# A change to a kernel

A Trainium2 kernel in raw Bass. Each change is traced through the code before it is run; then its result is given, and at the end why.

## The inputs

From the reference program:

~~~python
D_MODEL = 1024
BATCH = 1
SEQ = 512
DEPTH = 2
GRID_W = 64
CTX_LEN = 256
N_MIXERS = 2
N_ATTN_LAYERS = (DEPTH + N_MIXERS - 1) // N_MIXERS
N_RET_LAYERS = DEPTH // N_MIXERS
HEAD_DIM = 64
N_HEADS = D_MODEL // HEAD_DIM
N_KV_HEADS = N_HEADS // 4
GQA_GROUP = N_HEADS // N_KV_HEADS
WINDOW = 128
ATTN_BLOCK = 128
ATTN_PROJ = (N_HEADS + 2 * N_KV_HEADS) * HEAD_DIM
RET_HEADS = D_MODEL // 256
RET_QK_DIM = D_MODEL // RET_HEADS
RET_V_DIM = 2 * D_MODEL // RET_HEADS
RET_VWIDTH = 2 * D_MODEL
RET_CHUNK = 128
RET_PROJ = 2 * D_MODEL + 2 * RET_VWIDTH
D_FF = -(-8 * D_MODEL // (3 * 256)) * 256
ROPE_BASE = 10000.0
EPS = 1e-6
NEG_INF = -1e30
HY_WIDTH = D_MODEL // 4
HY_GROUPS = 4
ATT_WIDTH = D_MODEL // 2
ATT_HEADS = 4
ATT_HEAD_DIM = ATT_WIDTH // (2 * ATT_HEADS)
POOL_WINDOWS = (2, 4, 8, 16)
POOL_WIDTH = D_MODEL - HY_WIDTH - ATT_WIDTH
POOL_GROUP = POOL_WIDTH // len(POOL_WINDOWS)
IN_WIDTH = 3 * HY_WIDTH + 3 * ATT_WIDTH + POOL_WIDTH
ROPE_THETA = 500000.0
def setup_inputs(seed=0):
    out = dict(first_inputs(seed))
    for name, value in second_inputs(seed + 1).items():
        if name != "x":
            out[name + "_2"] = value
    return out
def setup_inputs(seed=0):
    import zlib
    import numpy as np
    out = dict(_drawn_inputs(seed))
    spreads = {}
    factors = {'norm1_g': 4.291,
     'norm2_g': 4.164,
     'attn_q_norm': 8.0,
     'attn_k_norm': 8.0,
     'attn_sink': 8.0,
     'ret_gn_g': 6.874,
     'hy_conv_b_2': 3.981,
     'hy_fb1_2': 5.807,
     'hy_freq1_2': 5.002,
     'hy_fb2_2': 4.341,
     'hy_freq2_2': 5.056,
     'att_lq1_2': 8.0,
     'att_lk1_2': 4.78,
     'att_lk2_2': 9.41,
     'att_subln_g_2': 3.531,
     'pool_b_2': 7.455,
     'pool_scale_2': 3.926,
     'moe_bgc_2': 5.582,
     'moe_bgf_2': 28.236,
     'ple_bg_2': 27.55,
     'att_lq2_2': 3.278}
    for name, (base, spread) in spreads.items():
        noise = np.random.default_rng([zlib.crc32(name.encode()), seed]).standard_normal(out[name].shape)
        drawn = base * np.exp(spread * noise) if base else spread * noise
        out[name] = jnp.asarray(drawn.astype(out[name].dtype))
    for name, factor in factors.items():
        out[name] = (out[name] * factor).astype(out[name].dtype)
    return out
~~~

## The kernel

This version passes the check below. Parts that the changes do not touch are left out, as marked.

~~~python
import itertools
import math
from contextlib import ExitStack
import numpy as np
import concourse.bass as bass
from concourse import mybir
from concourse.alu_op_type import AluOpType as ALU
F32 = mybir.dt.float32
F32R = mybir.dt.float32r
ACT = mybir.ActivationFunctionType
AX = mybir.AxisListType
P = 128
D = 1024
S = 512
L = 256
# ... lines 16 to 54 left out
UNITS = _plan()
# ... lines 56 to 64 left out
    def then_inc(self, sem, by):
        return self
# ... lines 67 to 69 left out
        self.e, self.met, self.at = e, {}, ()
    def wait_ge(self, sem, value):
        if self.met.get(sem.name, 0) < value:
            self.met[sem.name] = value
            if self.e is not None:
                self.e.wait_ge(sem, value)
    def matmul(self, o, w, x, first, last):
        return NOTHING if self.e is None else self.e.matmul(o, w, x, start=first, stop=last)
    def transpose(self, o, x, ident):
        return NOTHING if self.e is None else self.e.transpose(o, x, ident)
    def activation(self, *a, **k):
        return NOTHING if self.e is None else self.e.activation(*a, **k)
# ... lines 82 to 104 left out
        return NOTHING if self.e is None else self.e.dma_start(o, i, cond=used)
# ... lines 106 to 117 left out
        return 0 if self.e is None else self.e.value_load(x, min_val=low, max_val=high)
# ... lines 119 to 123 left out
    def done(self, *events, by=1):
        self.n += by
        for event in events:
            self.table[event] = self.n
        return self.sem, by
    def mark(self, event):
        self.table[event] = self.n
    def at(self, event):
        return self.sem, self.value(event)
    def value(self, event):
        return self.table[event] if self.sure else self.table.get(event, 0)
    def now(self):
        return self.sem, self.n
class Ring:
    def __init__(self, aps):
        self.aps, self.n, self.place, self.back, self.before = aps, 0, {}, {}, ()
    def restart(self):
        self.n = 0
    def take(self, name):
        self.place[name] = self.n
        self.n += 1
        return self.of(name)
    def of(self, name):
        return self.aps[self.place.get(name, 0) % len(self.aps)]
    def empty(self, name):
        n = self.place[name] - len(self.aps)
        return self.back.get(n, ()) if n >= 0 else self.before
    def give(self, name, *counts):
        self.back[self.place.get(name, -1)] = counts
    def behind(self, name, q):
        return self.back.get(self.place[name] + 1 + q - len(self.aps), ())
def build(nc, io, out):
    ctx = ExitStack()
    with ctx:
# ... lines 158 to 180 left out
        IDT = sb("IDT", [P, P])
        MEAN = {n: sb(f"MEAN{n}", [P, P]) for n in (128, 512, 1024)}
        BD64 = sb("BD64", [P, P])
        SM = sb("SM", [P, 1100])
# ... lines 185 to 191 left out
        PS = ctx.enter_context(nc.psum_tensor("PS", [P, 8, 512], F32))
# ... lines 193 to 204 left out
        XP = [(0, 0, S), (1, S, L)]
        XO = XP[:1]
        pe_done, act_done, dve_done, pool_done = (signal("s_" + n) for n in ("pe", "act", "dve", "pool"))
# ... lines 208 to 214 left out
        bank = ring([PS[:, i, :] for i in range(8)])
        small = [0]
        def sm(n):
# ... lines 218 to 220 left out
            return SM[:, a:a + n]
# ... lines 222 to 226 left out
        EPS6, EPS5, ONE = sm(1), sm(1), sm(1)
        class Weights:
            def __init__(self):
# ... lines 230 to 237 left out
                for u, (name, i) in enumerate(UNITS):
# ... lines 239 to 244 left out
                    if not self.plain[u]:
                        if name.startswith("win") and i == 13:
                            p = 3
                        elif name == "ret" and i % 16 == 7:
# ... lines 249 to 283 left out
        def hi_upto(act, event, last=len(UNITS)):
            while W.high < len(UNITS):
                u = W.high
                if u > last or W.left_at(u) > pe_done.value(event):
# ... lines 288 to 296 left out
        def lo_upto(pool, event, last=len(UNITS)):
            while W.next_low < len(UNITS):
# ... lines 299 to 302 left out
                if u > last or W.left_at(u) > pe_done.value(event):
# ... lines 304 to 328 left out
        def take_bank(pe, name, n=512):
            o = bank.take(name)[:, 0:n]
            for count in bank.empty(name):
                pe.wait_ge(*count)
            return o
        def pe_project(pe, key, kt, parts, x, ready=None):
            outs = [take_bank(pe, key + (j,), n) for j, _, n in parts]
            for k in range(kt):
                w = next_block(pe)
                for j, _, n in parts:
                    if ready is not None:
                        for count in ready(k, j):
                            pe.wait_ge(*count)
# ... lines 342 to 345 left out
                for i, (o, (hi, lo)) in enumerate(zip(outs, xs)):
                    events = [key + (parts[i][0],)] if k == kt - 1 else []
                    events += left() if i == len(parts) - 1 else []
                    m = pe.matmul(o, w[1], hi, False, k == kt - 1)
                    if events:
                        m.then_inc(*pe_done.done(*events))
        def pe_project_pair(pe, keys, parts, ready):
            outs = [[take_bank(pe, key + (j,), n) for j, _, n in parts] for key in keys]
            assert W.b == UB
            us = []
            for i, k in itertools.product(range(len(parts)), range(8)):
                j = parts[i][0]
                for z, key in enumerate(keys):
# ... lines 359 to 361 left out
                    if z == 0:
                        for count in ready(k, j):
                            pe.wait_ge(*count)
                    events = [key + (j,), *([("unit", u)] if i == len(parts) - 1 else [])] if k == 7 else []
                    three(pe, outs[z][i], [x[:, k * P:(k + 1) * P] for x in unit], h_pair(k, j), k == 0, k == 7, events)
        def pe_outputs(pe, key, kt, parts, x, ready, order=None):
            order = order or range(kt)
            outs = [[take_bank(pe, key + (m, j), n) for j, _, n in parts] for m in range(2)]
            for k, m in itertools.product(range(kt), range(2)):
                w = next_block(pe)
                for j, _, n in parts:
                    for count in ready(order[k], j):
                        pe.wait_ge(*count)
# ... lines 375 to 378 left out
                for i, (o, (hi, lo)) in enumerate(zip(outs[m], xs)):
                    events = [key + (m, parts[i][0])] if k == kt - 1 else []
                    events += left() if i == len(parts) - 1 else []
                    t = pe.matmul(o, w[1], hi, False, k == kt - 1)
                    if events:
                        t.then_inc(*pe_done.done(*events))
            for m in range(2, 8):
                pe_project(pe, key + (m,), kt, parts, lambda k, j: x(order[k], j))
        def three(pe, o, w, x, first, last, events=()):
            pe.matmul(o, w[0], x[0], first, False)
            pe.matmul(o, w[0], x[1], False, False)
            m = pe.matmul(o, w[1], x[0], False, last)
            if events:
                m.then_inc(*pe_done.done(*events))
# ... lines 393 to 396 left out
        def pe_tokens(pe, key, tl, us):
            j, c = (0, tl * P) if tl < 4 else (1, (tl - 4) * P)
            o = take_bank(pe, key)
# ... lines 400 to 402 left out
        sq_ring = ring([scr(4), scr(5), scr(6)])
        ACC = {0: scr(8), 1: scr(7, L)}
        def act_square(act, s, k, j, n, x, *counts):
            q = sq_ring.take(("sq", s, k, j))[:, 0:n]
            for count in (*sq_ring.empty(("sq", s, k, j)), *counts):
                act.wait_ge(*count)
            act.activation(q, x, ACT.Square).then_inc(*act_done.done(("sq", s, k, j)))
        def dve_add(dve, s, k, j, n):
            if k in (0, 7):
                return
            a = ACC[j][:, 0:n]
            q = sq_ring.of(("sq", s, k, j))[:, 0:n]
            before = a if k > 1 else sq_ring.of(("sq", s, 0, j))[:, 0:n]
            dve.wait_ge(*act_done.at(("sq", s, k, j)))
            dve.wait_ge(*dve_done.now())
            dve.tensor_tensor(a, before, q, ALU.add).then_inc(*dve_done.done(("sum", s, k, j)))
            sq_ring.give(("sq", s, k, j), dve_done.now())
            if k == 1:
                sq_ring.give(("sq", s, 0, j), dve_done.now())
# ... lines 422 to 458 stand in the diff
            dve.wait_ge(*act_done.at(("hi", s, k, j)))
            dve.scalar_tensor_tensor(HS[j].lo[:, k, :], h, B[:, k:k + 1], HS[j].hf[:, k, :], ALU.add, ALU.subtract).then_inc(
                *dve_done.done(("lo", s, k, j)))
            h_ring.give(("h", s, k, j), dve_done.now())
        def act_norm(act, s, k, j, n, B):
            h = h_ring.of(("h", s, k, j))[:, 0:n]
            act.wait_ge(*dve_done.at(("h", s, k, j)))
            act.activation(HS[j].hi[:, k, :], h, ACT.Identity, bias=B[:, k:k + 1]).then_inc(*act_done.done(("hi", s, k, j)))
            if k % 2:
                act.wait_ge(*act_done.now())
                act.activation(h, h, ACT.Identity, bias=B[:, k:k + 1]).then_inc(*act_done.done(("hb", s, k, j)))
        def pool_norm(pool, s, k, j, n):
            if k % 2 == 0:
                return
            h = h_ring.of(("h", s, k, j))[:, 0:n]
            pool.wait_ge(*act_done.at(("hb", s, k, j)))
            pool.tensor_tensor(HS[j].lo[:, k, :], h, HS[j].hf[:, k, :], ALU.subtract).then_inc(
                *pool_done.done(("lo", s, k, j)))
            h_ring.give(("h", s, k, j), pool_done.now())
        def free_h(eng, s):
            eng.wait_ge(*pe_done.at(("h used", s)))
# ... lines 480 to 500 stand in the diff
                    for j, _, n in group if k % 2 else ():
                        dve_norm_lo(dve, s, k - 1, j, n, B[:, 8 * j:8 * j + 8])
        def rms_pool(pool, s, parts, before):
            free_h(pool, before)
            for group in rms_groups(s, parts):
                for k in range(8):
                    for j, _, n in group:
                        pool_norm(pool, s, k, j, n)
        def dve_residual(dve, s, m, parts, gate, before):
            for j, _, n in parts:
                dve.wait_ge(*pe_done.at((s, "out", m, j)))
                if before is not None:
                    dve.wait_ge(*dve_done.at(("x", before, j, m)))
# ... lines 514 to 537 left out
        cpad = [sm(128), SM[:, 512:640]]
# ... lines 539 to 541 left out
        def sp_ada(sp, a, b):
            for m in range(a, b):
                if m >= 40:
                    sp.wait_ge(*pe_done.at(("ada", m - 8)))
                elif m >= 32:
                    sp.wait_ge(*pe_done.at(("q", 7, 1)))
                elif m >= 19:
                    sp.wait_ge(*pe_done.at(("ada", m - 3)))
                elif m >= 12:
# ... lines 551 to 558 left out
            for c in range(4):
                t = pe.matmul(ada_sums(b)[32 * c:32 * c + 32, :], cact[k], ada_slot(m)[:, 256 * c:256 * c + 256], k == 0, k == 7)
            t.then_inc(*pe_done.done(("ada", m)))
        def pe_ada(pe):
            pe.wait_ge(*prm_in.at("all"))
            pe.wait_ge(*dve_done.at("constants"))
            pe.wait_ge(*act_done.at("cact"))
            for m in range(16):
                if m % 8 == 0:
                    take_bank(pe, ("ada", m // 8))
# ... lines 569 to 574 stand in the diff
        def pe_ada_turn(pe, b):
            if b < 2:
                take_bank(pe, ("adaT", b))
            if b == 3:
                pe.wait_ge(*dve_done.at(("ada", 2)))
            pe.wait_ge(*act_done.at(("ada", b)))
            for z in range(2):
                t = pe.transpose(ada_turned(b)[:, z * P:z * P + P], ada_row(b)[:, z * P:z * P + P], IDT[:, :])
            t.then_inc(*pe_done.done(("adaT", b)))
        def act_start(act):
            act.dma_start(PRM[:, :], io["prm"]).then_inc(*prm_in.done(by=16))
            act.dma_start(IDT[:, :], io["ident"]).then_inc(*prm_in.done("all", by=16))
# ... lines 587 to 592 left out
            act.activation(IDR[:, :], IDT[:, :], ACT.Copy).then_inc(*act_done.done("idr"))
# ... lines 594 to 598 left out
        def act_ada(act):
            act_start(act)
            for k in range(8):
                for j, _, n in XP:
                    act_square(act, "att", k, j, n, XS[j][:, k, :], x_in.at("x"))
            act_ada_row(act, 0)
            for j, _, n in XP:
                act_root(act, "att", j, n, EPS6)
# ... lines 607 to 611 left out
            for k in range(8):
                for j, _, n in XP:
                    act_norm(act, "att", k, j, n, B[:, 8 * j:8 * j + 8])
# ... lines 615 to 623 left out
        def dve_ada(dve):
            dve.memset(EPS6, 1e-6).then_inc(*dve_done.done())
            dve.memset(EPS5, 1e-5).then_inc(*dve_done.done())
            dve.memset(ONE, 1.0).then_inc(*dve_done.done())
            for n in MEAN:
                dve.memset(MEAN[n][:, :], 1.0 / n).then_inc(*dve_done.done())
# ... lines 630 to 636 left out
            for k in range(8):
                for j, _, n in XP:
                    dve_add(dve, "att", k, j, n)
            for j, _, n in XP:
                dve_root(dve, "att", j, n)
# ... lines 642 to 648 left out
            for k in range(8):
                for j, _, n in XP:
                    dve_norm(dve, "att", k, j, n, A[:, 8 * j:8 * j + 8], B[:, 8 * j:8 * j + 8])
                for j, _, n in XP if k % 2 else ():
                    dve_norm_lo(dve, "att", k - 1, j, n, B[:, 8 * j:8 * j + 8])
# ... lines 654 to 680 left out
        def pool_ada(pool):
            lo_upto(pool, "start", 1)
            for k in range(8):
                for j, _, n in XP:
                    pool_norm(pool, "att", k, j, n)
# ... lines 686 to 699 left out
        SIDE = SM[:, 640:832]
        sinkp, sink8 = sm(16), sm(16)
        mx, arg, es = (SM[:, c:c + 24] for c in (864, 888, 912))
        dmax = SM[:, 840:864]
        dmaxr = SM[:, 840:864].bitcast(F32R)
        ONER = WG[:, 0, 0:P]
        HEADS = [("k", m) for m in range(2)] + [("q", m) for m in range(8)]
        def hn(i, role, j):
            if role == "q1":
                v = fin(i)
            else:
                c = 768 * int(role == "rr")
# ... lines 712 to 720 left out
        def pe_head(pe, key, ks):
            if ks[0] == 0:
                for j, _, n in XP:
                    take_bank(pe, key + (j,), n)
            pe_project_to(pe, [bank.of(key + (j,))[:, 0:n] for j, _, n in XP], key, 8, XP, h_pair, h_ready("att"), ks)
        def pe_head_pair(pe, keys):
            outs = [[take_bank(pe, key + (j,), n) for j, _, n in XP] for key in keys]
            assert W.b == UB
            units = []
            for z, k in PAIR_ORDER:
# ... lines 731 to 734 left out
                for j, _, n in XP:
                    for count in h_ready("att")(k, j) if z == 0 else ():
                        pe.wait_ge(*count)
                for o, (j, _, n) in zip(outs[z], XP):
# ... lines 739 to 741 left out
                for o, (j, _, n) in zip(outs[z], XP):
# ... lines 743 to 747 left out
        def pe_project_to(pe, outs, key, kt, parts, x, ready, ks=None):
            for k in ks or range(kt):
                w = next_block(pe)
                for j, _, n in parts:
                    for count in ready(k, j):
                        pe.wait_ge(*count)
# ... lines 754 to 757 left out
                for i, (o, (j, _, n)) in enumerate(zip(outs, parts)):
                    hi, lo = x(k, j)
                    events = [key + (j,)] if k == kt - 1 else []
                    events += left() if i == len(parts) - 1 else []
                    t = pe.matmul(o, w[1], hi, False, k == kt - 1)
                    if events:
                        t.then_inc(*pe_done.done(*events))
# ... lines 765 to 772 left out
        def pe_head_mean(pe, key):
            i = HEADS.index(key)
            for j, _, n in XP:
                if i < 4:
                    take_bank(pe, ("hm", key, j), n)
                else:
# ... lines 779 to 784 left out
                    if i >= 6 and j == 0:
                        pe.wait_ge(*dve_done.at(("x", "att", i // 2 - 3, 1, 6)))
                pe.wait_ge(*act_done.at(("hsq", key, j)))
                pe.matmul(mean_bank(key, j), BD64[:, :], hn(i, "sq", j), True, True).then_inc(*pe_done.done(("hm", key, j)))
        def act_head(act, key):
            i = HEADS.index(key)
            for j, _, n in XP:
# ... lines 792 to 795 left out
                act.activation(hn(i, "sq", j), head_bank(key, j), ACT.Square).then_inc(*act_done.done(("hsq", key, j)))
        def act_head_root(act, key):
            i = HEADS.index(key)
            for j, _, n in XP:
                act.wait_ge(*pe_done.at(("hm", key, j)))
                act.activation(hn(i, "rr", j), mean_bank(key, j), ACT.Sqrt, bias=EPS6).then_inc(*act_done.done(("hrr", key, j)))
# ... lines 802 to 840 left out
        def dve_head(dve, key):
            i = HEADS.index(key)
            for j, _, n in XP:
# ... lines 844 to 848 left out
                elif i >= 6:
# ... lines 850 to 854 left out
        def dve_head_root(dve, key):
            i = HEADS.index(key)
            for j, _, n in XP:
                rr, q1 = hn(i, "rr", j), hn(i, "q1", j)
                dve.wait_ge(*act_done.at(("hrr", key, j)))
                dve.reciprocal(rr, rr).then_inc(*dve_done.done())
                dve.wait_ge(*dve_done.now())
                dve.tensor_tensor(q1, q1, rr, ALU.mult).then_inc(*dve_done.done(("head", key, j) if j else ("hqr", key)))
                if j == 0:
                    dve.wait_ge(*dve_done.now())
                    dve.stream_shuffle(hn(i, "sq", j), q1, SW16).then_inc(*dve_done.done(("hsw", key)))
        def pool_head(pool, key):
            i = HEADS.index(key)
            q1, sq = hn(i, "q1", 0), hn(i, "sq", 0)
# ... lines 869 to 871 left out
            pool.tensor_tensor(sq, sq, SIN, ALU.mult).then_inc(*pool_done.done())
            pool.wait_ge(*pool_done.now())
            pool.tensor_tensor(q1, q1, sq, ALU.add).then_inc(*pool_done.done(("head", key, 0)))
# ... lines 875 to 886 left out
        def pe_max(pe, g, it):
# ... lines 888 to 895 left out
            elif g:
# ... lines 897 to 909 left out
        def pe_scores(pe, g, t):
# ... lines 911 to 921 left out
            if masked(blk, kt) is not None:
                pe.matmul(o, MSR[:, masked(blk, kt), :], IDR[:, :].unsqueeze(1).to_broadcast([P, 4, P]), False, False)
            pe.matmul(o, KHH[:, g, c:c + P], QS[:, :, q:q + P], False, False)
            pe.matmul(o, KLL[:, g, c:c + P], QS[:, :, q:q + P], False, True).then_inc(*pe_done.done(("st", g, t)))
        def pe_values(pe, g, t):
# ... lines 927 to 933 left out
            elif jt == 0 and blk == 1 and g:
                pe.wait_ge(*dve_done.at(("x", "att", g - 1, 0, OUT_EARLY[g - 1] - 2)))
# ... lines 936 to 940 left out
        def pe_att(pe):
# ... lines 942 to 947 left out
            pe_head_mean(pe, ("k", 1))
            pe_head(pe, ("q", 1), range(3, 8))
            us = [next_unit(pe), next_unit(pe)]
            for tl in range(6):
                pe_tokens(pe, ("vt", tl), tl, us)
                if tl == 0:
                    pe_head_mean(pe, ("q", 1))
            pe_done.mark(("unit", W.u - 1))
            pe_done.mark(("unit", W.u))
# ... lines 957 to 963 stand in the diff
                for it in range(24):
                    pe_max(pe, g, it)
                    if 0 < g < 3 and it == 0:
                        pe_next_head(pe, g, 0, range(4, 8))
                    if (g, it) in ADA_AT:
                        pe_ada_pair(pe, ADA_AT[g, it])
                    if (g, it) in ADA_TURN_AT:
                        pe_ada_turn(pe, ADA_TURN_AT[g, it])
                    if g == 0 and 4 <= it < 20 and it % 2:
# ... lines 973 to 990 left out
            pe_done.mark(("h used", "att"))
# ... lines 992 to 996 left out
        def pe_ada_pair(pe, m):
            if m == 24:
                pe.wait_ge(*act_done.at(("ada", 2)))
            elif m == 32:
# ... lines 1001 to 1003 left out
            elif m == 40:
                for j in range(2):
                    pe.wait_ge(*dve_done.at(("x", "att", 2, j, 2)))
            pe_ada_tile(pe, m)
            pe_ada_tile(pe, m + 1)
        def pe_next_head(pe, g, m, ks):
            key = ("q", 2 * g + 2 + m)
            if ks[0] == 0 and (g or m):
                for j in range(2):
                    pe.wait_ge(*dve_done.at(("hq1", ("q", 2 * g + 1 + m), j)))
                    if m and g:
                        pe.wait_ge(*dve_done.at(("x", "att", g - 1, j, 7)))
                pe.wait_ge(*act_done.at(("hrr", ("q", 2 * g + 1 + m), 1)))
            pe_project_to(pe, [PS[:, 6, :], PS[:, 7, 0:L]], key, 8, XP, h_pair, h_ready("att"), ks)
# ... lines 1018 to 1023 left out
        def pe_att_out(pe, g, m):
            a, b = out_banks(g, m)
            if (g, m) in OUT_LATE:
# ... lines 1027 to 1031 left out
                for j in range(2):
                    pe.wait_ge(*dve_done.at(("x", "att", *((2, j, 3) if n < 3 else (OUT_LATE[n - 3][0], j, OUT_LATE[n - 3][1])))))
            elif m == 0:
                pe.wait_ge(*dve_done.at(("sv", g, 5)))
                pe.wait_ge(*act_done.at(("hrr", ("q", 2 * g + 3), 0)))
            elif m == 1:
# ... lines 1038 to 1042 left out
            else:
                for j in range(2):
                    pe.wait_ge(*dve_done.at(("x", "att", g, j, m - 2)))
            pe_project_to(pe, [PS[:, a, :], PS[:, b, 0:L]], ("att", "out", g, m), 2, XP, lambda k, j: OP[g][j].pair(k),
# ... lines 1047 to 1049 left out
        def act_att(act):
# ... lines 1051 to 1053 left out
            act.activation(ONER, SM[:, 960:1088], ACT.Copy).then_inc(*act_done.done("masks"))
            def values(tl):
                hi_upto(act, ("vt", tl), UNITS.index(("att", 7)))
# ... lines 1057 to 1079 left out
            for g in range(4):
                if 0 < g < 3:
                    act_head(act, ("q", 2 * g + 2))
                for blk in range(6):
# ... lines 1084 to 1086 left out
                    if g and blk == 3:
                        hi_upto(act, ("att", "out", g - 1, 3, 1))
                if 0 < g < 3:
                    hi_upto(act, ("att", "out", g - 1, 7, 1))
# ... lines 1091 to 1113 left out
            act_table(act, ACT.Sqrt)
            for g, m in OUT_LATE:
                hi_upto(act, ("att", "out", g, m, 1))
                for j, _, n in XP if g == 3 else ():
                    act_square(act, "ff0", m, j, n, XS[j][:, m, :], dve_done.at(("x", "att", 3, j, m)))
# ... lines 1119 to 1141 left out
        def dve_att(dve):
            dve.memset(SM[:, 960:1088], 1.0).then_inc(*dve_done.done())
# ... lines 1144 to 1215 left out
        def dve_att_out(dve, g, m):
            for j, _, n in XP:
                key = ("att", "out", g, m, j)
                dve.wait_ge(*pe_done.at(key))
                if g:
                    dve.wait_ge(*dve_done.at(("x", "att", g - 1, j, m)))
# ... lines 1222 to 1224 left out
        def pool_diagonals(pool, g, blk):
# ... lines 1226 to 1231 left out
            pool.tensor_tensor(DG[blk % 2].rearrange("p (h q) -> p h q", h=4), eye,
                               dmax[:, c:c + 4].unsqueeze(2).to_broadcast([P, 4, P]), ALU.mult).then_inc(
                *pool_done.done(("dg", g, blk)))
        def pool_sink(pool, g, blk):
# ... lines 1236 to 1241 left out
            pool.tensor_tensor(ESD[n % 2].rearrange("p (h q) -> p h q", h=4), eye,
                               es[:, c:c + 4].unsqueeze(2).to_broadcast([P, 4, P]), ALU.mult).then_inc(
# ... lines 1244 to 1310 left out
        def act_ff(act, s, i, parts, before, following, square):
            rms_act(act, s, parts, AB[i][1][1], before)
            act_table(act, ACT.Silu)
            for c, nf in enumerate(CHUNKS):
                for f in range(nf):
# ... lines 1316 to 1320 left out
                    for j, _, n in parts:
                        hi_upto(act, (s, "gate", c, f, j))
                        v = act_ring.take((s, c, f, j))[:, 0:n]
                        for count in act_ring.empty((s, c, f, j)):
                            act.wait_ge(*count)
# ... lines 1326 to 1379 left out
        def dve_gather(dve, s, m):
# ... lines 1381 to 1383 left out
            dve.tensor_tensor(ACC[0], XS[0][:, 0, :] if m == 1 else ACC[0], XS[0][:, m, :], ALU.add).then_inc(
# ... lines 1385 to 1418 left out
        def pe_ret(pe):
            rms_pe(pe, "ret", XP)
            for h in range(4):
# ... lines 1422 to 1447 left out
                for m in range(4):
                    pe_project(pe, ("rg", h, m), 8, XO, h_pair)
                    if m < 2:
# ... lines 1451 to 1453 left out
                        pe.matmul(o, MEAN[512][:, :], RR, True, True).then_inc(*pe_done.done((name, h)))
# ... lines 1455 to 1458 left out
        def act_ret(act):
            rms_act(act, "ret", XP, AB[1][0][1], "ff0")
            for h in range(4):
# ... lines 1462 to 1479 left out
                act.activation(CX, DIF[:, 256:896], ACT.Exp, scale=lf, bias=lgL[:, h:h + 1]).then_inc(*act_done.done())
                act.activation(CY, DIF[:, 256:896], ACT.Exp, scale=nlb[:, h:h + 1], bias=lgS[:, h:h + 1]).then_inc(
# ... lines 1482 to 1499 left out
                act_table(act, ACT.Sqrt)
                for e in range(4):
                    q = gate_ring.take(("sq", h, e))
                    for count in gate_ring.empty(("sq", h, e)):
                        act.wait_ge(*count)
# ... lines 1505 to 1508 left out
                act.activation(RR, bank.of(("rvar", h)), ACT.Sqrt, bias=EPS6).then_inc(*act_done.done(("rroot", h)))
                bank.give(("rvar", h), act_done.now())
                for e in range(4):
                    if e == 2:
                        hi_upto(act, ("rg", h, 2, 0))
                    g = gate_ring.take(("g", h, e))
                    for count in gate_ring.empty(("g", h, e)):
                        act.wait_ge(*count)
# ... lines 1517 to 1525 left out
                if h == 3:
                    act_table(act, ACT.Sqrt)
# ... lines 1528 to 1531 left out
        def dve_ret(dve):
            rms_dve(dve, "ret", XP, AB[1][0][0], AB[1][0][1], "ff0")
# ... lines 1534 to 1536 left out
            for h in range(4):
                own()
                for isk, m in ret_qk():
                    key = ("rqk", h, isk, m, 0)
                    s1, s2 = turn_ring.take(key)
                    for count in turn_ring.empty(key):
                        dve.wait_ge(*count)
# ... lines 1544 to 1575 left out
                for e in range(1, 4):
                    q = [gate_ring.of(("sq", h, z)) for z in range(4)]
# ... lines 1578 to 1580 left out
                    for z in (0, 1) if e == 1 else (e,):
                        gate_ring.give(("sq", h, z), dve_done.now())
# ... lines 1583 to 1634 left out
        def pool_ret(pool):
            rms_pool(pool, "ret", XP, "ff0")
            for h in range(4):
# ... lines 1638 to 1648 left out
                for half in range(2):
                    for tl in range(6):
                        lo_upto(pool, ("rv", h, half, tl))
                    if half == 0:
                        pool.wait_ge(*act_done.at(("M1", h)))
                        pool.tensor_tensor(M1[:, 384:512], M1[:, 384:512], IDT[:, :], ALU.add).then_inc(*pool_done.done())
# ... lines 1655 to 1668 left out
        X = XS[0]
        def pe_layer_norm(pe, s):
            o = take_bank(pe, ("mu", s))
            pe.wait_ge(*dve_done.at(("sum", s, 6, 0)))
            pe.matmul(o, MEAN[1024][:, :], ACC[0], True, False)
            pe.wait_ge(*dve_done.at(("x", "ff1", 0, 7) if s == "ln0" else ("x", s, 7)))
            pe.matmul(o, MEAN[1024][:, :], X[:, 7, :], False, True).then_inc(*pe_done.done(("mu", s)))
            pe_variance(pe, s)
        def pe_variance(pe, s):
            o = take_bank(pe, ("mean", s, 0))
# ... lines 1679 to 1686 stand in the diff
                act_square(act, s, k, 0, S, X[:, k, :], dve_done.at(("c", s, k)))
            act_root(act, s, 0, S, EPS5)
            free_h(act, before)
            for k in range(8):
                act_norm(act, s, k, 0, S, b)
        def dve_layer_norm(dve, s, g, b, before):
            dve.wait_ge(*pe_done.at(("mu", s)))
            dve.wait_ge(*dve_done.now())
            for k in range(8):
                dve.tensor_tensor(X[:, k, :], X[:, k, :], bank.of(("mu", s)), ALU.subtract).then_inc(*dve_done.done(("c", s, k)))
            bank.give(("mu", s), dve_done.now())
            dve_root(dve, s, 0, S)
            free_h(dve, before)
# ... lines 1700 to 1703 left out
        def pool_layer_norm(pool, s, before):
            free_h(pool, before)
# ... lines 1706 to 1710 left out
        def h_stage(i):
            return "ln0" if i == 0 else ("ln2", 0)
# ... lines 1713 to 1730 left out
        rn, la, subg = SM[:, 488:490], SM[:, 490:494], SM[:, 494:495]
        nlam = la[:, 3:4]
        mx2, nm2, ss2, rs2 = (SM[:, 496 + 4 * k:500 + 4 * k] for k in range(4))
        vn = SM[:, 512:1024]
# ... lines 1735 to 1762 left out
        def pe_mix(pe, i):
# ... lines 1764 to 1768 left out
            for m in range(2, 6):
                pe_project(pe, ("u", i, m), 8, XO, h_pair)
                if m == 2:
                    take_bank(pe, ("fsum", i))
# ... lines 1773 to 1783 left out
            for c in range(2):
                for k in range(4):
                    o = take_bank(pe, ("vkT", i, c, k))
                    pe.wait_ge(*dve_done.at(("vT", i)))
                    pe.transpose(o[:, 0:P], vT[:, c, k * P:k * P + P], IDT[:, :]).then_inc(*pe_done.done(("vkT", i, c, k)))
            for c in range(2):
                o = take_bank(pe, ("pw", i, c))
# ... lines 1791 to 1797 left out
        def pe_hidden(pe, i, z, x):
            o = take_bank(pe, ("fh", i, z))
# ... lines 1800 to 1802 left out
        def pe_filter(pe, i, k):
            o = take_bank(pe, ("fk", i, k))
# ... lines 1805 to 1851 left out
        def pe_late_head(pe, i, m):
            pe.wait_ge(*(act_done.at(("vn", i)) if m == 3 else act_done.at(("qk", i, 3))))
            for k in range(8):
                w = next_block(pe)
                events = [("qk", i, m, 0)] if k == 7 else []
                three(pe, PS[:, 0, :], w, HS[0].pair(k), k == 0, k == 7, events + left())
        def pe_attention2(pe, i):
            def first(*banks):
                for n in range(bank.n - 8, bank.n):
                    for count in bank.back.get(n, ()) if n % 8 in banks else ():
                        pe.wait_ge(*count)
            for it in range(18):
                if it < 16:
                    h, blk = it // 4, it % 4
                    if it < 2:
                        first(4 + 2 * it, 5 + 2 * it)
# ... lines 1868 to 1876 left out
                if it == 0:
                    first(0)
                    pe_alternate(pe, i)
                if it < 3:
                    first(1 + it)
# ... lines 1882 to 1928 left out
        def pe_mean2(pe, i, h):
# ... lines 1930 to 1932 left out
            pe.matmul(OM[h], MEAN[128][:, :], ORR[h], True, True).then_inc(*pe_done.done(("om", i, h)))
        def act_put(act, i, k, x, *counts):
            for count in counts:
                act.wait_ge(*count)
# ... lines 1937 to 2038 left out
        def act_filter(act, i, k):
# ... lines 2040 to 2043 left out
            if k == 3:
                act.wait_ge(*dve_done.at(("rn", i)))
                act.activation(rn, rn, ACT.Sqrt, bias=EPS6).then_inc(*act_done.done(("rn", i)))
        def rot_before(i, m):
            return m - 1 if m not in (0, 4) else None
        def act_rot(act, i, m, x, last=len(UNITS)):
# ... lines 2050 to 2071 left out
        def act_mean(act, i, h):
            act.wait_ge(*pe_done.at(("om", i, h)))
            act.activation(ORR[h], OM[h], ACT.Sqrt, bias=EPS5).then_inc(*act_done.done(("or", i, h)))
# ... lines 2075 to 2284 left out
        def pool_rot(pool, i, m, last=len(UNITS)):
# ... lines 2286 to 2364 left out
        def act_embed(act, i, m):
# ... lines 2366 to 2368 left out
            for count in sig_ring.empty(("sg", i, m)):
                act.wait_ge(*count)
            act.wait_ge(*pe_done.at(key))
            act.activation(s, bank.of(key), ACT.Sigmoid, bias=pc("pleb", 8 * i + m)).then_inc(*act_done.done(("sg", i, m)))
# ... lines 2373 to 2386 left out
        def pe_route(pe, i):
# ... lines 2388 to 2391 left out
            for k in range(8):
                for count in h_ready(s)(k, 0):
                    pe.wait_ge(*count)
# ... lines 2395 to 2400 left out
            for tl in range(4):
                t = pe.transpose(o[:, 20 * tl:20 * tl + 20], LGS[0:20, tl * P:tl * P + P], IDT[0:20, 0:20])
                if tl < 2:
                    t.then_inc(*(in_free, out_free)[tl].done(("first", i)))
# ... lines 2405 to 2412 left out
            pe.matmul(o[:, 64:80], MEAN[128][:, :], TOT, True, True).then_inc(*pe_done.done(("pl", i)))
# ... lines 2414 to 2461 left out
        def dve_route(dve, i):
            def own():
                dve.wait_ge(*dve_done.now())
            def tt(o, a, b, op, *events):
                dve.tensor_tensor(o, a, b, op).then_inc(*dve_done.done(*events))
            def ts(o, a, c1, c2, op1, op2, *events):
                if op2 is None:
                    dve.tensor_scalar(o, a, c1, None, op1).then_inc(*dve_done.done(*events))
                else:
                    dve.tensor_scalar(o, a, c1, c2, op1, op2).then_inc(*dve_done.done(*events))
# ... lines 2472 to 2560 left out
            before, after = M1s[:, 0:48].rearrange("p (a e) -> p a e", a=3), M2s[:, 0:32].rearrange("p (a e) -> p a e", a=2)
# ... lines 2562 to 2567 left out
            dve.memset(before[:, 2, 0:FIRST], 0.0).then_inc(*dve_done.done())
# ... lines 2569 to 2576 left out
            dve.scalar_tensor_tensor(before[:, 1, :], upto, UNIT, some, ALU.is_le, ALU.mult).then_inc(*dve_done.done())
# ... lines 2578 to 2583 left out
            dve.reduce_sum(found, before).then_inc(*dve_done.done())
# ... lines 2585 to 2620 left out
            dve.wait_ge(*dve_done.at(("x", ("ln2", i), 7)))
# ... lines 2622 to 2647 left out
        def sp_experts(sp, i):
# ... lines 2649 to 2662 left out
            sp.wait_ge(*first_in.at(("first", i)))
# ... lines 2664 to 2683 left out
        def wait_copy(eng, i, n, u):
            if (n, u) == (0, 0):
                eng.wait_ge(*first_in.at(("first", i)))
            if u in (0, 4):
                eng.wait_ge(*unit_in[n][u // 4].at((i, n, u // 4)))
            before = step_before(n, u)
            eng.wait_ge(*pe_done.at(("step", i) + before if before else ("ep", i, 7, 0)))
# ... lines 2691 to 2699 left out
        def pe_step(pe, i, n, u, outs, x, first, last, events):
            if (n, u) == (0, 0):
                pe.wait_ge(*first_in.at(("first", i)))
# ... lines 2703 to 2706 left out
            for z in range(2):
# ... lines 2708 to 2712 left out
                t.then_inc(*pe_done.done(*events[z], *([("step", i, n, u)] if z else [])))
# ... lines 2714 to 2763 left out
        def pe_gather(pe, i):
            for role, n in [("gt", n) for n in range(4)] + [("mu2", 0), ("mu2", 1), ("var2", 0), ("var2", 1), ("gt", 4), ("gt", 5)]:
                bank.take((role, i, n))
            def first(role, n):
                for count in bank.empty((role, i, n)):
                    pe.wait_ge(*count)
# ... lines 2770 to 2786 left out
            def mean(tl):
# ... lines 2788 to 2825 left out
        def act_turn_block(act, i, n):
            if n == 1:
                act.wait_ge(*dve_done.at(("x", ("ln2", i), 7)))
# ... lines 2829 to 2858 left out
        def act_experts(act, i):
# ... lines 2860 to 2886 left out
            def root(tl):
                act.wait_ge(*pe_done.at(("var2", i, tl)))
                act.activation(r[:, tl * P:tl * P + P], end_bank(i, "var2", tl)[:, 0:P], ACT.Sqrt, bias=EPS5).then_inc(
# ... lines 2890 to 2901 left out
        def act_result(act):
            g, b = ln_parts("ln2", 1)
            for tl in range(4):
                act.wait_ge(*dve_done.at(("n2", tl)))
                for k in range(4):
                    x = X[:, k, tl * P:tl * P + P]
                    act.activation(x, x, ACT.Identity, scale=g[:, k:k + 1], bias=b[:, k:k + 1]).then_inc(
# ... lines 2909 to 2924 left out
        def dve_experts(dve, i):
# ... lines 2926 to 2938 left out
            def add(tl):
                for z in range(2):
                    x = X[:, 4 * z:4 * z + 4, tl * P:tl * P + P]
                    dve.wait_ge(*pe_done.at(("gt", i, tl, z)))
                    dve.wait_ge(*dve_done.at(("x", ("ln2", i), 7)))
# ... lines 2944 to 2952 left out
            def inverse(tl):
                a = r[:, tl * P:tl * P + P]
                dve.wait_ge(*act_done.at(("root2", i, tl)))
                dve.reciprocal(a, a).then_inc(*dve_done.done(("rr", ("ln2", i), 0), ("rr2", i, tl)))
                if i == 1:
                    dve.wait_ge(*dve_done.now())
                    dve.tensor_tensor(tokens(tl), tokens(tl), a.unsqueeze(1).to_broadcast([P, 8, P]), ALU.mult).then_inc(
# ... lines 2960 to 2972 left out
        def dve_gates(dve, i):
            for tl in range(4):
                for c, w in enumerate((w1, w2)):
                    dve.tensor_scalar(GATE[2 * tl + c], IDT[:, :], w[:, tl:tl + 1], None, ALU.mult).then_inc(
                        *dve_done.done(("gate", i)))
        def dve_norms(dve, s, g, b, before):
            dve.wait_ge(*dve_done.at(("rr", s, 0)))
# ... lines 2980 to 3066 left out
        def sp_program(sp):
            ada_after = {0: (12, 16), 3: (16, 19), 7: (19, 32), 18: (32, 48)}
            sp_ada(sp, 0, 12)
            first = UNITS.index(("ff0", 0))
# ... lines 3071 to 3083 left out
        for _ in range(2):
# ... lines 3085 to 3209 left out
    for n, (at, w) in PCOLS.items():
# ... lines 3211 to 3274 left out
~~~

## The check

Each version is built for the chip and then run in the instruction-level simulator with its race detector on. The run must end, and the outputs must be finite and agree with the reference within bounds. A version can fail by a data race, a semaphore race, a deadlock, NaN or inf, wrong values, a read of memory that it has not written, or a refusal by the build. The simulator fills memory that was never written with NaN and refuses most reads of bytes that still belong to an earlier tile.

## Change 1, to the kernel above

~~~diff
--- before.py
+++ after.py
@@ -422,37 +422,51 @@
         def pe_mean(pe, s, j, n):
             o = take_bank(pe, ("mean", s, j), n)
             pe.wait_ge(*dve_done.at(("sum", s, 6, j)))
-            pe.matmul(o, MEAN[1024][:, :], ACC[j][:, 0:n], True, False)
+            pe_columns(pe, o, ACC[j], n, True, False)
             pe.wait_ge(*act_done.at(("sq", s, 7, j)))
-            pe.matmul(o, MEAN[1024][:, :], sq_ring.of(("sq", s, 7, j))[:, 0:n], False, True).then_inc(
-                *pe_done.done(("mean", s, j)))
+            pe_columns(pe, o, sq_ring.of(("sq", s, 7, j)), n, False, True).then_inc(*pe_done.done(("mean", s, j)))
             sq_ring.give(("sq", s, 7, j), pe_done.now())
+        def pe_columns(pe, o, x, n, first, last):
+            for c in range(n // P):
+                t = pe.matmul(o[:, c:c + 1], x[:, c * P:c * P + P], MEAN[1024][:, 0:1], first and c == 0, last and c == n // P - 1)
+            return t
+        def root_column(j, n):
+            return SM[:, 1092 + 4 * j:1092 + 4 * j + n // P]
+        def pe_root(pe, s, j, n):
+            o, r = take_bank(pe, ("rb", s, j), n), root_column(j, n)
+            pe.wait_ge(*dve_done.at(("rr", s, j)))
+            for c in range(n // P):
+                t = pe.matmul(o[:, c * P:c * P + P], r[:, c:c + 1].to_broadcast([P, P]), IDT[:, :], True, True)
+            t.then_inc(*pe_done.done(("rb", s, j)))
         h_ring = ring([scr(0), scr(1), scr(2), scr(3)])
         tables = itertools.count()
         def act_table(act, function):
             n = next(tables) % 64
             act.activation(TBL[:, n:n + 1], EPS6, function).then_inc(*act_done.done())
         def act_root(act, s, j, n, eps):
-            r = sq_ring.take(("rr", s, j))[:, 0:n]
-            for count in sq_ring.empty(("rr", s, j)):
-                act.wait_ge(*count)
             act.wait_ge(*pe_done.at(("mean", s, j)))
-            act.activation(r, bank.of(("mean", s, j))[:, 0:n], ACT.Sqrt, bias=eps).then_inc(*act_done.done(("rr", s, j)))
+            act.activation(root_column(j, n), bank.of(("mean", s, j))[:, 0:n // P], ACT.Sqrt, bias=eps).then_inc(
+                *act_done.done(("rr", s, j)))
             bank.give(("mean", s, j), act_done.now())
         def dve_root(dve, s, j, n):
-            r = sq_ring.of(("rr", s, j))[:, 0:n]
+            r = root_column(j, n)
             dve.wait_ge(*act_done.at(("rr", s, j)))
             dve.reciprocal(r, r).then_inc(*dve_done.done(("rr", s, j)))
-            dve.wait_ge(*dve_done.now())
         def dve_norm(dve, s, k, j, n, A, B, *counts):
             h = h_ring.take(("h", s, k, j))[:, 0:n]
             for count in (*h_ring.empty(("h", s, k, j)), *counts):
                 dve.wait_ge(*count)
-            r = sq_ring.of(("rr", s, j))[:, 0:n]
+            if s[0] == "ln2":
+                r = sq_ring.of(("rr", s, j))[:, 0:n]
+            else:
+                r = bank.of(("rb", s, j))[:, 0:n]
+                dve.wait_ge(*pe_done.at(("rb", s, j)))
             dve.scalar_tensor_tensor(h, XS[j][:, k, :], A[:, k:k + 1], r, ALU.mult, ALU.mult).then_inc(
                 *dve_done.done(("h", s, k, j)))
-            if k == 7:
+            if k == 7 and s[0] == "ln2":
                 sq_ring.give(("rr", s, j), dve_done.now())
+            elif k == 7:
+                bank.give(("rb", s, j), dve_done.now())
         def dve_norm_lo(dve, s, k, j, n, B):
             h = h_ring.of(("h", s, k, j))[:, 0:n]
             dve.wait_ge(*dve_done.at(("h", s, k, j)))
@@ -480,21 +494,24 @@
         def rms_pe(pe, s, parts):
             for j, _, n in parts:
                 pe_mean(pe, s, j, n)
+            if s != "att":
+                for j, _, n in parts:
+                    pe_root(pe, s, j, n)
         def rms_groups(s, parts):
             return [[part] for part in parts]
         def rms_act(act, s, parts, B, before):
+            for j, _, n in parts:
+                act_root(act, s, j, n, EPS6)
+            free_h(act, before)
             for group in rms_groups(s, parts):
-                for j, _, n in group:
-                    act_root(act, s, j, n, EPS6)
-                free_h(act, before)
                 for k in range(8):
                     for j, _, n in group:
                         act_norm(act, s, k, j, n, B[:, 8 * j:8 * j + 8])
         def rms_dve(dve, s, parts, A, B, before):
+            for j, _, n in parts:
+                dve_root(dve, s, j, n)
+            free_h(dve, before)
             for group in rms_groups(s, parts):
-                for j, _, n in group:
-                    dve_root(dve, s, j, n)
-                free_h(dve, before)
                 for k in range(8):
                     for j, _, n in group:
                         dve_norm(dve, s, k, j, n, A[:, 8 * j:8 * j + 8], B[:, 8 * j:8 * j + 8])
@@ -569,6 +586,8 @@
                 pe_ada_tile(pe, m)
                 if m == 11:
                     rms_pe(pe, "att", XP)
+            for j, _, n in XP:
+                pe_root(pe, "att", j, n)
             for b in range(2):
                 pe_ada_turn(pe, b)
             pe_done.mark(("h used", "start"))
@@ -957,7 +976,7 @@
             for n in range(bank.n - 8, bank.n):
                 for count in bank.back.get(n, ()):
                     pe.wait_ge(*count)
-            bank.n += 4
+            bank.n += 2
             for g in range(4):
                 if 0 < g < 3:
                     pe_next_head(pe, g, 0, range(0, 4))
@@ -1679,8 +1698,9 @@
             for k in range(8):
                 pe.wait_ge(*act_done.at(("sq", s, k, 0)))
                 events = [("mean", s, 0)] if k == 7 else []
-                pe.matmul(o, MEAN[1024][:, :], sq_ring.of(("sq", s, k, 0)), k == 0, k == 7).then_inc(*pe_done.done(*events))
+                pe_columns(pe, o, sq_ring.of(("sq", s, k, 0)), S, k == 0, k == 7).then_inc(*pe_done.done(*events))
                 sq_ring.give(("sq", s, k, 0), pe_done.now())
+            pe_root(pe, s, 0, S)
         def act_layer_norm(act, s, b, before):
             act_table(act, ACT.Sqrt)
             for k in range(8):
~~~

### Trace

1. The hunks in order.
- `pe_mean`: two full-width matmuls become `pe_columns`, which fills 4 or 2 single columns of the mean bank.
- `root_column`: new columns of SM, 1092:1096 for j=0 and 1096:1098 for j=1.
- `pe_root`: new ring bank `("rb", s, j)`, with a wait on DVE `rr` and an increment of pe_done.
- `act_root`/`dve_root`: work on the columns. The sq_ring take and its waits go, and so does the trailing DVE self-wait.
- `dve_norm`: reads the rb bank unless `s[0] == "ln2"`, and gives it back at k=7.
- `rms_pe`: adds roots except for att. `rms_act`/`rms_dve`: all roots now come before `free_h`.
- `pe_ada`: roots after tile 15. `pe_att`: `bank.n += 4` becomes `+= 2`.
- `pe_variance`: columns, then `pe_root`.

2. Arithmetic of `pe_columns`. The stationary operand is `x[:, c*P:c*P+P]` and the moving operand is `MEAN[1024][:, 0:1]`. Output column c on partition m is therefore the sum over k of x[k, 128c+m]/1024, the mean for token 128c+m. The Sqrt reads `[:, 0:n // P]`, that is [P,4] or [P,2], the same shape as `root_column`.

3. Does the start flag destroy other columns? In `pe_mean` the first call has start only at c=0. That clears the bank's bits, writes column 0 and sets its bit. c=1..3 run without start and find clear bits, so they overwrite. The second call has no start, finds four set bits and adds. This agrees with the PSUM page of the Trainium skill on first_mm and per-column bits. In `pe_variance`, k=0,c=0 starts; k=3 adds to all four columns; k=7,c=3 stops. No start follows the group's first matmul in this bank, so the sums are whole.

4. `pe_root`: the stationary is `r[:, c:c+1].to_broadcast([P, P])`, so lhsT[k,m]=r[k], and the moving operand is IDT. Output [m, 128c+n] is r[n], equal on all partitions, which is the layout `dve_norm` multiplies by. Each of the four matmuls has start and stop. The later starts clear bits, not data, and nothing accumulates afterwards. For n=256 only two chunks are written and only 0:256 is read. IDT is awaited by `prm_in.at("all")` and MEAN by `"constants"`, both earlier in `pe_ada`.

5. Legality. Outputs are fp32 in one PSUM bank. `dve_norm` has one PSUM tensor (r), one SBUF tensor (XS) and a pointer scalar, within the one-PSUM-input limit. Pool reads h and hf only, never rb. The broadcast is a zero free step with dim 0 still the partitions. MEAN is filled by a DVE memset and IDT by DMA, and these same tensors already fed the old matmuls and transposes. The columns end at 1098 of 1100.

6. Do other users hold SM 1092:1098? Printed ranges reach 1088 (`SM[:, 960:1088]`). The allocator's bound and some slices are left out. No printed line overlaps.

7. Reuse of `root_column`. Could ACT of the next stage overwrite r while PE still reads it? `act.wait_ge(*pe_done.at(("mean", s, j)))` waits for a later pe_done count than the previous stage's `rb`. Matmuls complete in program order per the Trainium skill's TensorE page. ACT writes, DVE inverts after `act_done rr`, and PE reads after `dve_done rr`, so the chain is complete.

8. The removed `dve.wait_ge(*dve_done.now())` also covered XS written by earlier DVE adds. Is that order lost? `dve_norm` now waits on `pe_done.at(("rb", s, j))`; that matmul waited for the `rr` count of dve_done. The printed DVE writes each increment dve_done, so reaching that count means the earlier ones are done. The order comes back through PE. For ("ln2", i), `dve_norms` has its own rr wait, though the lines after it are left out.

9. Cycle for ordinary stages: PE runs mean0, mean1, rb0, rb1. rb0 needs DVE `rr`, which needs ACT `rr`, which needs mean0. Roots now precede `free_h` on ACT and DVE, and Pool takes no part in them. Nothing in the chain needs a projection that comes after rb on PE. Under the old per-group order, root j=1 stood behind norm j=0, which would now wait on rb0; with two roots first, even that does not arise.

10. Cycle for att. PE does means at m=11, tiles 12..15, roots, then `pe_ada_turn`. DVE does its roots before the hidden lines that precede the norms. ACT does `act_ada_row(act, 0)` and then its roots. rb thus does not need the turns that follow it. Had the roots stayed in `rms_pe` at m=11, tiles 12..15 would only have been delayed; the guard `s != "att"` defers them.

11. Bank positions. In att: ada at 0,1; means 2,3; rb 4,5; adaT 6,7 (formerly 4,5). Heads start at 8 instead of 6. A later taker of bank 4 waits for `bank.give(("rb", s, j), dve_done.now())` after norm k=7, which needs no later head. Before the fixed banks, PE waits for all of the last eight gives. Two extra takes plus `+= 2` equals the former `+= 4`, so the phase of the ring after attention is unchanged.

12. Later stages add takes without compensation: two each for ff0 and ret, one per S-wide stage. Do fixed banks then meet live ring tiles? `first(*banks)` selects by `n % 8` from the last eight positions, so it follows any phase. `pe_late_head` writes PS bank 0 behind its own events; its call site is left out. What re-enters the ring after `pe_attention2` is left out too.

13. Ring room: mean0, mean1, rb0, rb1 plus four pair outputs make eight distinct banks. In ret and ff1 the old tenants are the previous stage's outputs, consumed by the residual adds that the means already depend on.

14. sq_ring loses the rr takes, so att uses 16 instead of 18 and ff0 starts at slot 1 of 3. In att and ff0 each take of a square still waits for the give three earlier: DVE gives k=0..6 and PE gives k=7. Fixed users of those scratch tiles are left out. ff0 squares wait on the x of group 3, late in attention. The `ln2` branch still uses `sq_ring.of(("rr", s, j))` and gives it, matching its unchanged producer.

15. Forecast: no printed line yields a fault. The riskiest new access is DVE's read of rb without its self-wait, closed by `dve.wait_ge(*pe_done.at(("rb", s, j)))` over PE's wait on `rr`. What remains is a hidden dependence on ring phase in mixer 2, or a hidden user of SM 1092:1098. A pass is the likelier result.

Verdict before the run: it passes the check (chance of passing: 70 in 100).

### Result

The version passed the check. It also gave the right result on a Trainium2 chip.

## Why change 1 passed

A near version failed with a data race:

~~~text
PsumBankConflict: PSUM bank conflict (core 0): PE WRITE(PS) and the earlier DVE READ(PS) both use PSUM bank 2, partitions 0-31, and nothing orders them: the earlier instruction is DVE instruction #437 and engine PE is only synchronized with DVE instructions through #435.
[cut]
~~~

From that version to this one:

~~~diff
--- before.py
+++ after.py
@@ -977,5 +977,5 @@
                 for count in bank.back.get(n, ()):
                     pe.wait_ge(*count)
-            bank.n += 4
+            bank.n += 2
             for g in range(4):
                 if 0 < g < 3:
~~~

The place most easily broken is the ring's phase where attention stops using the ring and addresses PSUM banks by number. `pe_root` now takes a bank for each of the two parts of "att", so the ring advances by two more positions before `pe_att` reaches its skip. The loop in front of it, `for n in range(bank.n - 8, bank.n)`, waits for the returns of the last eight tiles only.

The skip then moves the count past positions that nobody took. With `bank.n += 2`, two takes more and two skipped fewer leave the count, modulo 8, where the old kernel had it, so the ring tiles taken next fall on their old banks and meet the waits written for that layout. This holds only until the next stage's own `pe_root` takes, which nothing compensates, as step 12 notes.

The near version kept `bank.n += 4`. The tiles taken after the skip then sat two banks further round than in the passing version. Its run reports a PE write and an earlier DVE read, both on bank 2, partitions 0-31, with PE synchronized with DVE only through #435 while the reader is #437. The message names no source line; likely a ring take after attention got a position whose `bank.back` entry does not cover the DVE reader of a fixed bank. The rule behind it is in the code: `empty` orders a bank only through the tile eight positions earlier, so here the reader of a fixed bank needs another wait.

The trace in hindsight. The forecast was right. Step 11 decided it: "Two extra takes plus `+= 2` equals the former `+= 4`", and recounting two parts in XP, one `take_bank` each, confirms it. Step 9 rightly follows the roots through ACT, DVE and PE without a cycle. Step 6 rested on the left-out allocator of SM, and step 12 on left-out takes after `pe_attention2`; step 14 left the fixed users of the scratch tiles open. The pass settles the doubts about SM 1092:1098 and the later ring phase for this program in the simulator, and the chip gave the right result too.

To carry over. When a change adds ring takes ahead of code that addresses the same PSUM banks by number, recount the ring position modulo its eight banks and check that any constant skip still leaves later tiles on banks whose last readers are covered by recorded returns or by other waits.
